# A change to a kernel

A Trainium2 kernel in raw Bass. Each change is traced through the code before it is run; then its result is given, and at the end why.

## The inputs

From the reference program:

~~~python
D_MODEL = 1024
BATCH = 1
SEQ = 512
DEPTH = 2
DEC_BATCH = 1
DEC_SEQ = 32
PAST_LEN = 512
CHUNK = 64
EPS = 1e-6
N_AB = (DEPTH + 1) // 2
N_C = DEPTH // 2
H_A = D_MODEL // 256
DK_A = 128
DV_A = 128
CONV_W = 4
A_QK = H_A * DK_A
A_V = H_A * DV_A
CONV_DIM = 2 * A_QK + A_V
H_B = D_MODEL // 256
HD_B = 128
B_W = H_B * HD_B
FOX_QBLK = 128
HQ_C = D_MODEL // 64
HKV_C = HQ_C // 4
G_C = HQ_C // HKV_C
HD_C = 64
WINDOW = 128
NB_C = WINDOW // CHUNK
H_X = 4
HD_X = 128
MEM_LEN = 256
D_FF = 4 * D_MODEL
AB_IN = CONV_DIM + A_V + 2 * H_A + 3 * B_W + H_B
AB_MIX = A_V + B_W
C_IN = (HQ_C + 2 * HKV_C) * HD_C
C_MIX = HQ_C * HD_C
kernel_name = 'hybrid_stream_gdn_fox_swa_step'
~~~

The reference program's inputs, by name, type and shape:

~~~text
x_prompt: float32 [1, 512, 1024]
mem_prompt: float32 [1, 256, 1024]
x_sample: float32 [1, 32, 1024]
state_gdn: float32 [1, 1, 4, 128, 128]
state_gdn_conv: float32 [1, 1, 3, 1536]
cache_fox_k: float32 [1, 1, 512, 4, 128]
cache_fox_v: float32 [1, 1, 512, 4, 128]
cache_fox_logf: float32 [1, 1, 512, 4]
cache_swa_k: float32 [1, 1, 128, 4, 64]
cache_swa_v: float32 [1, 1, 128, 4, 64]
cache_mem_k: float32 [2, 1, 256, 4, 128]
cache_mem_v: float32 [2, 1, 256, 4, 128]
g_mix: float32 [2, 1024]
w_in_ab: float32 [1, 1024, 3596]
conv_w_a: float32 [1, 4, 1536]
a_log_a: float32 [1, 4]
dt_bias_a: float32 [1, 4]
onorm_g_a: float32 [1, 128]
f_bias_b: float32 [1, 4]
w_out_ab: float32 [1, 1024, 1024]
w_in_c: float32 [1, 1024, 1536]
sinks_c: float32 [1, 16]
w_out_c: float32 [1, 1024, 1024]
g_mem: float32 [2, 1024]
w_xkv: float32 [2, 1024, 1024]
g_cross: float32 [2, 1024]
w_xq: float32 [2, 1024, 512]
w_xo: float32 [2, 512, 1024]
g_mlp: float32 [2, 1024]
w_up: float32 [2, 1024, 4096]
w_down: float32 [2, 4096, 1024]
g_final: float32 [1024]
~~~

## The kernel

This version passes the check below. Parts that the changes do not touch are left out, as marked.

~~~python
import concourse.bass as bass
from concourse import mybir
from contextlib import ExitStack
def build_program(nc, t):
    f32, f32r = mybir.dt.float32, mybir.dt.float32r
    ALU, ACT, AX = mybir.AluOpType, mybir.ActivationFunctionType, mybir.AxisListType
    D = t["x_prompt"].shape[2]
    NPT = t["x_prompt"].shape[1]
    NS = t["x_sample"].shape[1]
    N = NPT + NS
    HALF = N // 2
    KT = D // 128
    H = t["state_gdn"].shape[2]
    HD = 128
# ... lines 15 to 18 left out
    WIN = t["cache_swa_k"].shape[2]
# ... lines 20 to 24 left out
    TT = NPT // 128
    NTOK = TT + 1
    EPS = 1e-6
    BIG = 1e30
    TOK = [(j, 128 * j, 128) for j in range(TT)] + [(TT, NPT, NS)]
    UPAD = PAD + NPT + PAD + NS
    GATES = 3 * H
# ... lines 32 to 45 left out
    def last_tile(name):
        return DRAINED[name] + LIN[name][2] * LIN[name][3]
# ... lines 48 to 57 left out
    with ctx:
        def sem(name):
            return ctx.enter_context(nc.semaphore(name))
        cursor = [(nc.sbuf_base + 31) // 32 * 32]
        def place(name, shape, dt=f32, at=None):
            size = 4
            for n in shape[1:]:
                size *= n
            size = (size + 31) // 32 * 32
            if at is None:
                at = cursor[0]
                cursor[0] += size
            return nc.alloc_sbuf_tensor_at(name, shape, dt, offset=at)
# ... lines 71 to 79 left out
        rstd = place("rstd", [128, N])
# ... lines 81 to 83 left out
        sq = place("sq", [128, 2, N])
        probs3 = place("probs3", [128, 3, N], at=acc_at)
        probs4 = place("probs4", [128, 4, N], at=acc_at - 4 * N)
        ident = place("ident", [128, 128])
        ones = place("ones", [128, 128])
        upper_at = cursor[0]
        upper = place("upper", [128, NPT])
        chunk_upper = place("chunk_upper", [128, 128])
        chunk_later = place("chunk_later", [128, 128])
        chunk_mask = place("chunk_mask", [128, 128])
        chunk_rows = place("chunk_rows", [128, 2, 128])
# ... lines 95 to 106 left out
        eps_col = place("eps_col", [128, 1])
# ... lines 108 to 110 left out
        rs = place("rs", [128, 3, 2])
# ... lines 112 to 132 left out
        (ua, z, vb_f, kb_f, qb_f, vb_n, nF, PT0) = arena(
            ("ua", [128, NCONV, UPAD]), ("z", [128, H, N]),
            ("vb_f", [128, H, N]), ("kb_f", [128, H, N]), ("qb_f", [128, H, N]),
            ("vb_n", [128, NTOK, H * HD]), ("nF", [128, H, N]),
            ("PT0", [128, 2, 5 * 128]))
# ... lines 138 to 154 left out
        head_squares = place("head_squares", [128, 2, N], at=peak[0])
# ... lines 156 to 159 left out
        def region(at):
            end = [at]
            def more(name, shape, dt=f32):
                b = place(name, shape, dt, at=end[0])
# ... lines 164 to 166 left out
                end[0] += (size + 31) // 32 * 32
                return b
            return more, end
        more, end = region(gates_start)
        gates_raw = more("gates_raw", [128, NTOK, GATES])
# ... lines 172 to 177 stand in the diff
        LT, Tm, TmT, Xm = [[delta_buf(f"{n}{c}", [128, H, 64 if c < 2 else NS]) for c in range(3)]
                           for n in ("LT", "Tm", "TmT", "Xm")]
        BT = [delta_buf(f"BT{c}", [128, 2, H, 64 if c < 2 else NS]) for c in range(3)]
        dec = Xm
        AT = [delta_buf(f"AT{j}", [128, H, 64 if j < TT else NS]) for j in range(NTOK)]
        kd = [place(f"kd{j}", [128, H, 128], at=xh_at + 4 * H * 128 * j) for j in range(TT)] + [
            delta_buf("kd_s", [128, H, 128])]
        vbt = [place(f"vbt{j}", [128, H, 128], at=xl_at + 4 * H * 128 * j) for j in range(TT)] + [
            delta_buf("vbt_s", [128, H, 128])]
        um = [place(f"um{j}", [128, H, 128], at=xl_at + 4 * H * 128 * j) for j in range(TT)] + [
            delta_buf("um_s", [128, H, 128])]
        assert 4 * H * 128 * TT <= 4 * H * N
        kbe = [delta_buf(f"kbe{j}", [128, H, 128]) for j in range(NTOK)]
        wq = [place(f"wq{j}", [128, H, 256], at=stage_at + 4 * 2048 * (3 if j < 2 else 5) + 4 * H * 256 * (j % 2))
              for j in range(TT)] + [place("wq_s", [128, H, 2 * NS], at=stage_at + 4 * 2048 * 2)]
        assert 2 * H * 256 <= 2048
        grow = delta_buf("grow", [128, 2, H, 128])
# ... lines 195 to 201 stand in the diff
        head_ss = rs[:, 0:2, :].rearrange("p a b -> p (a b)")
        head_rr = rr[:, 0:2, :].rearrange("p a b -> p (a b)")
        assert delta_end[0] <= gates_start, (delta_end[0], gates_start)
# ... lines 205 to 208 left out
        kx_rows, vx_rows = mem_buf("kx_rows", [128, 2, H * HD]), mem_buf("vx_rows", [128, 2, H * HD])
# ... lines 210 to 240 left out
        LP = ctx.enter_context(nc.psum_tensor("LP", [128, 4, 512], f32))
        MP = ctx.enter_context(nc.psum_tensor("MP", [128, 4, 512], f32))
# ... lines 243 to 254 left out
        drained = sem("drained")
# ... lines 256 to 264 left out
        gate_pe, gate_act, gate_dve = sem("gate_pe"), sem("gate_act"), sem("gate_dve")
        conv_act, conv_dve = sem("conv_act"), sem("conv_dve")
        turn_pe, turn_act = sem("turn_pe"), sem("turn_act")
        sc_ready, nm_ready, ex_ready, rr_ready = sem("sc_ready"), sem("nm_ready"), sem("ex_ready"), sem("rr_ready")
        p_ready = sem("p_ready")
        tr_ready, pt_ready, o_ready, oh_ready, ol_ready = (sem("tr_ready"), sem("pt_ready"), sem("o_ready"),
                                                           sem("oh_ready"), sem("ol_ready"))
        inv_pe, inv_act, inv_dve, inv_pool = [[sem(f"inv_{e}{c}") for c in range(3)]
# ... lines 273 to 279 stand in the diff
        cross_loaded, cross_turned, cross_copied = sem("cross_loaded"), sem("cross_turned"), sem("cross_copied")
        swa_loaded, swa_stored = sem("swa_loaded"), sem("swa_stored")
# ... lines 282 to 288 left out
        y_scaled, y_turned, y_left, y_right, y_stored = (sem("y_scaled"), sem("y_turned"), sem("y_left"),
                                                         sem("y_right"), sem("y_stored"))
# ... lines 291 to 300 stand in the diff
                                                         sem("late_loaded"))
        stack_out, stack_copied = sem("stack_out"), sem("stack_copied")
# ... lines 303 to 305 left out
        UNITS, GROUP = [], {}
        def group(name, units):
            GROUP[name] = (len(UNITS), len(units))
# ... lines 309 to 318 left out
        def fox_units():
            out = []
            for h in range(H):
                hd = slice(h * HD, (h + 1) * HD)
                for j, a, P in TOK[:TT]:
                    o = (slice(None), H + h, slice(a, a + P))
                    out.append(unit(kind="fox", P=P, q=[qb_f[:, h, a:a + P]], keys=[[(kb_f[:, h, 0:a + P], a + P)]],
                                    bias=nF[:, h, :], PT=PT0,
# ... lines 327 to 329 left out
            out.insert(2, unit(kind="fox", P=H * NS, stack=H, q=[qb_f[:, h, NPT:N] for h in range(H)],
                               keys=[[(kpT[:, h, :], PAST), (kb_f[:, h, NPT:N], NS)] for h in range(H)],
                               bias=nF_s[:, :], PT=PT0,
# ... lines 333 to 335 left out
        def cross_units():
            out = []
            for h in range(0, H, 2):
                for j, a, P in TOK[:TT]:
# ... lines 340 to 342 left out
                    out.append(unit(kind="cross", h=h, P=P, q=[q_x[:, g, a:a + P] for g in (h, h + 1)],
                                    keys=[[(kvT[:, g, :], MEM)] for g in (h, h + 1)], scale=1.0,
                                    PT=PTX, v=vv, D=HD, hi=xh[o], lo=xl[o]))
# ... lines 346 to 373 left out
        STREAM = {0: 0, 1: 1, 2: 0, 3: 1, TT: 2}
        ROUND = {0: 0, 1: 0, 2: 1, 3: 1, TT: 0}
        WIDTH = {j: 64 if P == 128 else P for j, a, P in TOK}
# ... lines 377 to 395 left out
        def recurrence_order():
            def norm(name, j, h=0):
                return "norm", name, j, h
            behind = {}
            for j, n_ in zip(OUTS, OUTS[1:]):
# ... lines 401 to 412 stand in the diff
            out = []
            turns = [("turn",) + t for t in FIRST_TURNS]
            recs = recurrence_order()
            for r, tiles in enumerate(((0, 1, TT), (2, 3))):
                names = ["gram", "turns"] + [f"{w}{n}" for n in SIZES for w in ("x", "d")] + ["uw"]
                later = [x for x in recs if r and x[0][2] in (0, 1, TT)]
                for i, name in enumerate(names):
# ... lines 420 to 439 left out
        SUMS = ((128, slice(0, TT), 0), (NS, slice(TT, NTOK), 4 * H * TT))
# ... lines 441 to 448 left out
        FLIPPED = H // 2
        SPREAD = [h + FLIPPED * i for h in range(FLIPPED) for i in range(2)]
        def flips(at):
            straight, turned_ = slice(at, at + FLIPPED), slice(at + FLIPPED, at + H)
# ... lines 453 to 467 left out
        PIECES = 4
# ... lines 469 to 482 left out
        def _(sp):
# ... lines 484 to 566 left out
            for j in (TT - 1, TT):
                P, to = TOK[j][2], "p" if j < TT else "s"
# ... lines 569 to 689 left out
        def _(pe):
# ... lines 691 to 766 left out
            def attention(name, also=lambda i: None):
# ... lines 768 to 784 left out
                def turn(u):
                    U = UNITS[u]
                    P, G_ = U["P"], U["G"]
# ... lines 788 to 792 left out
                    for g in range(G_):
                        at = g * U["nk"]
                        for c, (n, _) in enumerate(U["v"]):
                            to = (c * G_ + g) * P
# ... lines 797 to 802 left out
                def values(u):
# ... lines 804 to 820 left out
                    for g in range(1 if shared else G_):
                        w = (G_ if shared else 1) * P
                        for c, (n, v) in enumerate(U["v"]):
                            at = (c * G_ + g) * P
                            mm = pe.matmul(MP[0:U["D"], 2 + u % 2, g * P:g * P + w], v[g],
                                           U["PT"][0:n, u % 2, at:at + w], start=(c == 0), stop=(c == last),
                                           skip_group_check=True)
# ... lines 828 to 900 left out
            def forget_sums():
                pe.wait_ge(gate_dve, GATE_LOGF)
                pe.wait_ge(gate_in, 16 * 3)
                for i, logf in enumerate((gates_raw[:, 0:TT, 2 * H:3 * H], lf_past[:, :, :])):
                    out = MP[:, 0, TT * H * i:TT * H * (i + 1)].rearrange("p (j h) -> p j h", h=H)
                    pe.matmul(out, upper[:, 0:128], logf, start=(i == 0), stop=False, skip_group_check=True)
                    for j in range(TT - 1):
                        pe.matmul(out[:, j + 1:TT, :], ones[:, :],
                                  logf[:, j:j + 1, :].to_broadcast([128, TT - 1 - j, H]), start=False, stop=False,
                                  skip_group_check=True)
# ... lines 911 to 913 left out
                pe.matmul(out, upper[0:NS, 0:NS], gates_raw[0:NS, TT, 2 * H:3 * H], start=False, stop=True,
                          skip_group_check=True).then_inc(forget_pe, 1)
# ... lines 916 to 918 left out
            pe.transpose(MP[0:2 * NCONV * PAD, 3, 0:128], conv_new[:, :, :, :].rearrange("p a i f -> p (a i f)"),
                         ident[:, :]).then_inc(conv_turned, 1)
            def forget_rows():
                pe.wait_ge(forget_act, 1)
                pe.wait_ge(gate_act, 3)
# ... lines 924 to 941 left out
            pe.wait_ge(drained, last_tile("in_b"))
            pe.wait_ge(turn_act, 2 * NTOK)
            def forget_rows_sample():
# ... lines 945 to 949 left out
                for h in range(H):
                    own = forget[0:NS, 2 * TT * H + h:2 * TT * H + h + 1].to_broadcast([NS, NS])
                    mm = pe.matmul(LP[NS * h:NS * h + NS, 3, 0:NS], own, ident[0:NS, 0:NS], start=True, stop=True,
                                   skip_group_check=True)
                mm.then_inc(rows_pe, 1)
            def delta_sums(i):
                f = (i - 2) // 2
                if i == -1:
                    forget_rows_sample()
# ... lines 959 to 989 stand in the diff
                if use:
                    pe.wait_ge(turn_used, use)
                for h in range(H):
                    if kind == "w":
                        p = chunks_of(j)[1]
                        mm = pe.matmul(MP[:, 0, h * 64:h * 64 + 64], kbe[j][p, h, :], TmT[STREAM[j]][p, h, :],
                                       start=True, stop=True, skip_group_check=True)
                    elif kind == "g":
                        mm = pe.matmul(MP[:, 0, h * P:h * P + P], gates[0:P, j, H + h:H + h + 1].to_broadcast([P, 128]),
                                       chunk_upper[0:P, 0:P], start=True, stop=True, skip_group_check=True)
                    elif kind == "o":
                        if h == 0:
                            pe.wait_ge(norm_mul, OUTS.index(j) + 1)
                        to = 2 * (h % FLIPPED) + h // FLIPPED if j < TT else h
# ... lines 1004 to 1008 left out
            def inverse(name, j):
                _, a, P = TOK[j]
                s, r, C = STREAM[j], ROUND[j], WIDTH[j]
                b0, b1, w, parts = inv_bank(j, 0), inv_bank(j, 1), H * C, chunks_of(j)
# ... lines 1013 to 1017 left out
                def mm_(out, lhsT, rhs, start=True, stop=True):
                    return pe.matmul(out, lhsT, rhs, start=start, stop=stop, skip_group_check=True)
                def each():
                    return [(h, p) for h in range(H) for p in parts]
                def each_crossed():
                    return [(h, p, to) for h in range(H) for p, to in crossed(j)]
                if name == "gram":
# ... lines 1025 to 1027 left out
                    for p in parts:
                        m = chunk_mask[p, p].rearrange("p (o n) -> p o n", o=1).to_broadcast([C, H, C])
                        mm_(b0[p, 0:w].rearrange("p (h n) -> p h n", h=H), ident[p, p], m, stop=False)
# ... lines 1031 to 1045 stand in the diff
                        pe.wait_ge(sum_act, 1)
                        keep_busy(6, MP[:, 1, :])
                    dve_at("gram")
                    for h, p, to in each_crossed():
                        mm = mm_(b1[to, h * C:h * C + C], TmT[s][p, h, :], ident[p, p])
                    mm.then_inc(inv_pe[s], 1)
                elif name[0] == "x":
# ... lines 1053 to 1075 left out
                else:
                    dve_at(f"dtt{sizes[-1]}")
                    pe.wait_ge(turn_used, max(TURNS.index(("k", j)), TURNS.index(("v", j))) + 1)
                    for h, c in [(h, c) for h in range(H) for c in range(len(parts))]:
                        p, to = home_rows(j, h, c), 128 * out_slot(j, h, c)
# ... lines 1081 to 1084 left out
            def recurrence(name, j, c):
# ... lines 1086 to 1088 left out
                if name == "ws":
# ... lines 1090 to 1101 left out
                    if j < TT:
                        for h in SPREAD:
                            half, to = home(h, c), 128 * (h % FLIPPED)
# ... lines 1105 to 1109 left out
                        for h in SPREAD:
                            half, to = home(h, c), 128 * (h % FLIPPED)
# ... lines 1112 to 1124 left out
                elif j < TT:
                    for h in SPREAD:
                        p, to = home_rows(j, h, c), 128 * (h % FLIPPED)
# ... lines 1128 to 1360 left out
        def _(act):
# ... lines 1362 to 1453 left out
            for name in ("g_mix", "g_cross", "g_mlp", "g_final", "g_mem"):
                g = t[name]
                rows_ = KT * (g.shape[0] if len(g.shape) > 1 else 1)
# ... lines 1457 to 1512 left out
            def gate_chain():
                act.wait_ge(gate_dve, 4)
                act.activation(gates_all[:, :, :], gates_all[:, :, :], ACT.Exp).then_inc(gate_act, 1)
                act.activation(gate_par[:, 0, :], gate_par[:, 0, :], ACT.Exp).then_inc(gate_act, 1)
                act.wait_ge(gate_act, 5)
                act.activation(gates_all[:, :, :], gates_all[:, :, :], ACT.Ln, bias=one_col[:, :]).then_inc(gate_act, 1)
# ... lines 1519 to 1521 left out
                inst.then_inc(gate_act, 1)
# ... lines 1523 to 1525 left out
            for T in range(NCONV):
# ... lines 1527 to 1536 left out
                if T == 6:
                    for h in range(H):
                        act.wait_ge(rows_pe, h + 1)
                        act.copy(nF[:, h, 0:NPT], MP[:, h, :]).then_inc(rows_act, 1)
                if T == 7:
                    for j, a, P in TOK:
                        row = k_out[j][:, :] if j < TT else k_out_s[:, :]
                        act.wait_ge(turn_pe, j + 1)
                        act.copy(row, MP[0:P, j % 4, :]).then_inc(turn_act, 1)
# ... lines 1546 to 1550 left out
                if T == 9:
                    for j, a, P in TOK:
                        act.wait_ge(turn_pe, NTOK + j + 1)
                        act.copy(vb_n[0:P, j, :], MP[0:P, (NTOK + j) % 4, :]).then_inc(turn_act, 1)
                if T == 4:
                    act.wait_ge(conv_turned, 1)
                    act.copy(conv_newT[:, :], MP[0:2 * NCONV * PAD, 3, 0:128]).then_inc(conv_out, 1)
# ... lines 1558 to 1560 left out
                        store(t[o][0, 0].rearrange("i (f p) -> (i f) p", p=128), conv_newT[R * s:R * s + R, :])
            act.wait_ge(stored, 16 * STORES[0])
            for c in range(PAST // 128):
# ... lines 1564 to 1585 stand in the diff
                        act.wait_ge(head_sum, f - 1)
                    if f == 0:
                        act.wait_ge(conv_act, NCONV + 1)
                    act.activation(head_squares[:, f % 2, :], ua[:, f, 0:N], ACT.Square).then_inc(head_sq, 1)
            attention("fox", delta_rstds)
            act.wait_ge(ol_ready, sum(GROUP["fox"]))
# ... lines 1592 to 1612 stand in the diff
                use = TURNS.index((kind, j))
                if kind in ("k", "o"):
                    return
                act.wait_ge(turn_done, use + 1)
                if kind == "v":
                    for h in range(H):
                        inst = act.activation(vbt[j][0:P, h, :], MP[0:P, 0, 128 * h:128 * h + 128], ACT.Copy,
                                              scale=gates[0:P, j, h:h + 1])
# ... lines 1621 to 1631 left out
            def inverse(name, j):
                _, a, P = TOK[j]
                s, r, C = STREAM[j], ROUND[j], WIDTH[j]
                b0, b1, w = inv_bank(j, 0), inv_bank(j, 1), H * C
# ... lines 1636 to 1662 left out
            def norm(name, j, h):
                _, a, P = TOK[j]
                n_ = OUTS.index(j)
                if name == "sq":
                    if h == 0 and n_:
                        act.wait_ge(norm_rs, n_)
                    if j == TT or h % FLIPPED == 0:
                        act.wait_ge(rec_act, CHUNKS.index((j, h // FLIPPED if j < TT else 0)) + 1)
                    unread = um[0] if j == TT - 1 else kd[j]
                    inst = act.activation(unread[0:P, h, :], o_rows[j][0:P, h, :], ACT.Square,
                                          accum_out=head_ss[0:P, h:h + 1])
# ... lines 1674 to 1682 stand in the diff
                    act.activation(head_rr[0:P, :], head_ss[0:P, :], ACT.Exp, scale=-0.5).then_inc(norm_rs, 1)
                elif name == "hi":
                    act.wait_ge(turn_used, TURNS.index(("o", j)) + 1)
                    act.copy(y_split[:, 0:H, a:a + P], z[:, :, a:a + P]).then_inc(head_hi, 1)
            for what in DELTA:
                if what == ("inv", "x16", 0):
                    act.wait_ge(w_loaded[0], 16 * (LIN["out0"][0] // 2 + 1))
                    act.copy(wh[0][:, 1024:2048], stage[0][:, 1024:2048]).then_inc(fox_hi, 1)
                if what == ("rec", "ws", 2, 0):
                    act.wait_ge(rec_pe, 1)
                    act.copy(wh[0][:, 0:1024], stage[0][:, 0:1024]).then_inc(w_hi, 1)
# ... lines 1694 to 1699 left out
            def layer_end(l):
                act.wait_ge(stored, 16 * STORES[0])
                for T in range(KT):
# ... lines 1703 to 1705 left out
                    if T == 1:
# ... lines 1707 to 1713 left out
                        act.activation(mem_rs[:, :], mem_rs[:, :], ACT.Exp, scale=-0.5).then_inc(mem_act, 1)
# ... lines 1715 to 1800 left out
            def window_attention():
                def exps(u):
# ... lines 1803 to 1809 left out
                    for g in range(4 if j < TT else 1):
                        inst = act.activation(pq[u % 3][:, g, 0:w], sA[:, s, g, 0:w], ACT.Exp,
                                              bias=nm_q[:, s, g:g + 1], scale=-1.0, accum_out=rs_q[:, s, g:g + 1])
# ... lines 1813 to 1853 left out
            for P, part in ((128, slice(0, TT)), (NS, slice(TT, NTOK))):
                step(act.activation(token_rstd[0:P, part], MP[0:P, 0, part], ACT.Ln, bias=eps_col[0:P, :],
                                    scale=1.0 / D))
# ... lines 1857 to 1867 left out
        def _(dve):
# ... lines 1869 to 2014 left out
            def gate_chain():
# ... lines 2016 to 2030 left out
                dve.wait_ge(gate_act, 6)
# ... lines 2032 to 2051 left out
            for f in range(NCONV):
# ... lines 2053 to 2055 left out
                if f < 2 * H:
                    dve.tensor_tensor(two((kb_f, vb_f)[f // H][:, f % H, :]), banks(f), two(rstd[:, :]), ALU.mult
                                      ).then_inc(drained, 1)
                else:
                    dve.scalar_tensor_tensor(out=two(qb_f[:, f % H, :]), in0=banks(f), scalar=HD ** -0.5,
                                             in1=two(rstd[:, :]), op0=ALU.mult, op1=ALU.mult).then_inc(drained, 1)
# ... lines 2062 to 2064 left out
                    attention_masks()
            def delta_scales(i):
                if i == 1:
# ... lines 2068 to 2089 stand in the diff
                if kind == "k":
                    dve.wait_ge(turn_done, use + 1)
                    kn = MP[0:P, 0, :].rearrange("p (h n) -> p h n", h=H)
                    def over(at):
                        return gsm[0:P, j, at:at + 4].rearrange("p (h o) -> p h o", o=1).to_broadcast([P, H, 128])
                    dve.tensor_tensor(kbe[j][0:P, :, :], kn, over(12), ALU.mult)
                    dve.tensor_tensor(kd[j][0:P, :, :], kn, over(8), ALU.mult).then_inc(turn_used, 1)
                elif kind == "o":
                    dve.wait_ge(turn_done, use + 1)
                    if j < TT:
                        o_ = MP[:, 0, :].rearrange("p (s n) -> p s n", s=2)
                        parts = [(z[:, 0:2, a:a + 64], o_[:, :, 0:64]), (z[:, 0:2, a + 64:a + P], o_[:, :, 192:256]),
                                 (z[:, 2:4, a:a + P], o_[:, :, 64:192])]
                    else:
                        parts = [(z[:, :, a:a + P], MP[:, 0, 0:H * P].rearrange("p (h n) -> p h n", h=H))]
# ... lines 2105 to 2108 left out
                elif kind == "g":
# ... lines 2110 to 2113 left out
                    C = P // 2 if j < TT else P
                    dve.tensor_tensor(wq[j][:, :, C:C + P], qT, grow[:, GROWS.index(j) % 2, :, 0:P], ALU.mult
                                      ).then_inc(grow_used, 1)
            def inverse(name, j):
                _, a, P = TOK[j]
                s, r, C = STREAM[j], ROUND[j], WIDTH[j]
                b0, b1, w, sizes = inv_bank(j, 0), inv_bank(j, 1), H * C, sizes_of(j)
# ... lines 2121 to 2125 left out
                if name == "gram":
# ... lines 2127 to 2130 left out
                    dve.tensor_tensor(LT_, LT_, heads(b0, w), ALU.mult).then_inc(inv_dve[s], 1)
# ... lines 2132 to 2134 left out
                    dve.tensor_tensor(TmT_, over(chunk_ident[0:P, 0:C]), TmT_, ALU.subtract).then_inc(inv_dve[s], 1)
                elif name[0] == "d":
                    k = sizes.index(int(name[1:]))
                    names = [f"dt{sizes[k]}"] if k < len(sizes) - 1 else []
                    for step_ in names + [f"dtt{sizes[k]}"]:
                        dve.wait_ge(inv_pe[s], count_of(INV_PE[s], step_, r))
                        if step_[:3] == "dtt":
                            dve.wait_ge(inv_dve[s], count_of(INV_DVE[s], f"dtt{sizes[k - 1]}" if k else "gram", r))
                            dve.tensor_tensor(TmT_, TmT_, heads(b1, 0), ALU.subtract).then_inc(inv_dve[s], 1)
                        else:
# ... lines 2145 to 2147 left out
                            dve.tensor_tensor(T_, T_, heads(b0, w), ALU.subtract).then_inc(inv_dve[s], 1)
            def recurrence(name, j, c):
                q, p = CHUNKS.index((j, c)), chunks_of(j)[c]
                old, new = (2, 3) if j == TT else (c, 1 - c)
                if name == "ws":
                    dve.wait_ge(rec_pe, 3 * q + 1)
                    if j < TT:
                        dve.tensor_tensor(vnew[:, 0:2, :], um[j][:, 2 * c:2 * c + 2, :],
                                          w_bank.rearrange("p (s n) -> p s n", s=2),
                                          ALU.subtract).then_inc(rec_dve, 1)
                    else:
                        dve.tensor_tensor(vnew[p, :, :], um[j][p, :, :],
                                          sample_bank[p, :].rearrange("p (h n) -> p h n", h=H),
                                          ALU.subtract).then_inc(rec_dve, 1)
                elif name == "ds":
                    dve.wait_ge(rec_pe, 3 * q + 2)
                    for h in range(H):
                        inst = dve.scalar_tensor_tensor(out=S[:, new, h, :], in0=S[:, old, h, :],
                                                        scalar=eg[:, j, c, h:h + 1],
                                                        in1=update_bank(h), op0=ALU.mult, op1=ALU.add)
                    inst.then_inc(rec_dve, 1)
# ... lines 2169 to 2175 stand in the diff
                                      ALU.mult).then_inc(norm_mul, 1)
                elif name == "lo":
                    dve.wait_ge(head_hi, n_ + 1)
                    dve.tensor_tensor(y_split[:, H:2 * H, a:a + P], z[:, :, a:a + P],
                                      y_split[:, 0:H, a:a + P].bitcast(f32), ALU.subtract).then_inc(low_done, 1)
            for what in DELTA:
                {"inv": inverse, "turn": turn_in, "rec": recurrence, "norm": norm}[what[0]](*what[1:])
            def layer_end(l):
                for T in range(KT):
# ... lines 2185 to 2193 left out
                    for k in MEM_PARTS.get(T, ()):
                        dve.wait_ge(mem_act, (KT + 1) * l + k + 2)
                        at = MEM * (k // 4)
                        dve.scalar_tensor_tensor(out=ml[:, k, :], in0=MP[:, k % 4, at:at + MEM],
                                                 scalar=gain(7 + l, k), in1=mh[:, k, :].bitcast(f32),
                                                 op0=ALU.mult, op1=ALU.subtract).then_inc(mem_dve, 1)
                accumulate(3 * l + 1, KT - 1)
                t0 = LIN[f"mem{l}"][1]
                for T in range(KT):
                    dve.wait_ge(product_done, t0 + T + 1)
                    dve.tensor_copy(kvT[:, T, :], LP[:, 2 * (T % 2), 0:MEM]).then_inc(drained, 1)
# ... lines 2205 to 2207 left out
                for m in range(H):
                    dve.wait_ge(product_done, t0 + m + 1)
                    dve.scalar_tensor_tensor(out=two(q_x[:, m, :]), in0=banks(m), scalar=HD ** -0.5,
                                             in1=two(rstd[:, :]), op0=ALU.mult, op1=ALU.mult).then_inc(drained, 1)
# ... lines 2212 to 2365 left out
def kernel(**inputs):
# ... lines 2367 to 2391 left out
    for name, shape in outs:
        t[f"o_{name}"] = nc.dram_tensor(f"o_{name}", shape, _mybir.dt.float32, kind="ExternalOutput").ap()
# ... lines 2394 to 2396 left out
~~~

## The check

Each version is built for the chip and then run in the instruction-level simulator with its race detector on. The run must end, and the outputs must be finite and agree with the reference within bounds. A version can fail by a data race, a semaphore race, a deadlock, NaN or inf, wrong values, a read of memory that it has not written, or a refusal by the build. The simulator fills memory that was never written with NaN and refuses most reads of bytes that still belong to an earlier tile. The race detector takes semaphore waits and drains, with what follows from them, as order. Queue order serves between TensorE's matmuls and transposes, except in the row-tile case below; on another engine it does not order a compute instruction's write after an earlier compute instruction's read, whatever the distance. It also counts as data races, when nothing orders them, two engines on one PSUM bank and 32-partition quadrant, reads included; two matmuls from different row tiles of one tiling mode into one bank and quadrant; and two Pool instructions in which different Q7 cores both read or both write the same 16 partitions, the cores being counted from each operand's start partition. A wait on an engine's compute instruction covers its earlier compute instructions. Most reads of SBUF or PSUM bytes last written under another tensor's name are refused, padding included.

## Change 1, to the kernel above

~~~diff
--- before.py
+++ after.py
@@ -172,6 +172,7 @@
         gate_tmp = more("gate_tmp", [128, NTOK, GATES])
         gates_all = more("gates_all", [128, NTOK, GATES])
         gates = gate_tmp
+        pick = place("pick", [128, 4 * H], at=end[0] - 4 * NTOK * GATES)
         lf_past = more("lf_past", [128, PAST // 128, H])
         peak[0] = max(peak[0], end[0])
         delta_buf, delta_end = region(delta_at)
@@ -195,7 +196,10 @@
         vnew = delta_buf("vnew", [128, H, 128])
         S = delta_buf("S", [128, 4, H, 128])
         gsm = delta_buf("gsm", [128, NTOK, 16])
-        neg_g = delta_buf("neg_g", [128, NTOK, H])
+        neg_key = delta_buf("neg_key", [128, NTOK, H])
+        key_beta = delta_buf("key_beta", [128, NTOK, H])
+        norm_eps = delta_buf("norm_eps", [128, NTOK, H])
+        head_ln, head_scale = [delta_buf(n_, [128, NTOK, 2 * H]) for n_ in ("head_ln", "head_scale")]
         eg = delta_buf("eg", [128, NTOK, 2, H])
         o_rows = [ua[:, 2 * H:3 * H, 128 * j:128 * j + 128] for j in range(TT)] + [um[TT][:, :, :]]
         y_split = place("y_split", [128, 2 * H, UPAD], f32r, at=ARENA)
@@ -273,7 +277,7 @@
                                               for e in ("pe", "act", "dve", "pool")]
         rec_pe, rec_act, rec_dve = sem("rec_pe"), sem("rec_act"), sem("rec_dve")
         sum_pe, sum_act, sum_dve = sem("sum_pe"), sem("sum_act"), sem("sum_dve")
-        neg_ready = sem("neg_ready")
+        neg_ready, beta_ready, scale_ready = sem("neg_ready"), sem("beta_ready"), sem("scale_ready")
         turn_done, turn_used, grow_used = sem("turn_done"), sem("turn_used"), sem("grow_used")
         s_loaded = sem("s_loaded")
         mem_loaded, mem_act, mem_dve, mem_pe = sem("mem_loaded"), sem("mem_act"), sem("mem_dve"), sem("mem_pe")
@@ -291,10 +295,12 @@
         arena_free = sem("arena_free")
         rows_pe, rows_act = sem("rows_pe"), sem("rows_act")
         forget_pe, forget_act, mask_ready = sem("forget_pe"), sem("forget_act"), sem("mask_ready")
-        head_sq, head_sum, head_ln, head_exp, head_mul = (sem("head_sq"), sem("head_sum"), sem("head_ln"),
-                                                          sem("head_exp"), sem("head_mul"))
+        head_sq, head_sum, head_rows, head_turned = (sem("head_sq"), sem("head_sum"), sem("head_rows"),
+                                                     sem("head_turned"))
+        head_logs, head_exp, pick_ready = sem("head_logs"), sem("head_exp"), sem("pick_ready")
         head_hi = sem("head_hi")
         norm_sq, norm_ln, norm_rs, norm_mul = sem("norm_sq"), sem("norm_ln"), sem("norm_rs"), sem("norm_mul")
+        norm_mean = sem("norm_mean")
         gate_in, vpast_in = sem("gate_in"), sem("vpast_in")
         kpast_in, conv_turned, conv_out = sem("kpast_in"), sem("conv_turned"), sem("conv_out")
         first_loaded, first_hi, first_lo, late_loaded = (sem("first_loaded"), sem("first_hi"), sem("first_lo"),
@@ -401,12 +407,13 @@
                 last = ("ws", n_ + 1, 0) if n_ + 1 < TT else ("o", n_, 1)
                 for where, items in (((("ws", n_, 0)), [norm("sq", j, 0), norm("sq", j, 1)]),
                                      (("ds", n_, 0), [norm("sq", j, 2), norm("sq", j, 3)]),
-                                     (("o", n_, 0), [norm("rs", j)]), (("ws", n_, 1), [norm("mul", j)]),
+                                     (("o", n_, 0), [norm("mean", j), norm("rs", j)]), (("ws", n_, 1), [norm("mul", j)]),
                                      (("ds", n_, 1), [("turn", "o", j), norm("hi", j)]), (last, [norm("lo", j)])):
                     behind.setdefault(where, []).extend(items)
             j = TT - 1
             behind["o", j, 0] += [norm("sq", j, 0), norm("sq", j, 1)]
-            behind["o", j, 1] += [norm("sq", j, 2), norm("sq", j, 3), norm("rs", j), norm("mul", j), ("turn", "o", j),
+            behind["o", j, 1] += [norm("sq", j, 2), norm("sq", j, 3), norm("mean", j), norm("rs", j), norm("mul", j),
+                                  ("turn", "o", j),
                                   norm("hi", j), norm("lo", j)]
             return [[("rec", name, j, c)] + behind.get((name, j, c), []) for j, c in CHUNKS for name in ("ws", "ds", "o")]
         def delta_order():
@@ -959,31 +966,40 @@
                 if i == 0:
                     pe.wait_ge(rows_act, H + 1)
                     pe.wait_ge(turn_act, 2 * NTOK + PAST // 128)
+                if i == GROUP["fox"][1] - 1:
+                    pe.wait_ge(nm_ready, i)
+                    pe.wait_ge(gate_act, 7)
+                    for P, part, at in SUMS:
+                        n_ = H * (part.stop - part.start)
+                        sums = [chunk_upper[0:P, 0:P], chunk_later[0:P, 0:P], chunk_rows[0:P, 0, :],
+                                chunk_rows[0:P, 1, :]]
+                        for m_, m in enumerate(sums[:3 if P < 128 else 4]):
+                            mm = pe.matmul(LP[0:P if m_ < 2 else 128, 1, at + n_ * m_:at + n_ * m_ + n_], m,
+                                           gates[0:P, part, H:2 * H], start=True, stop=True, skip_group_check=True)
+                    mm.then_inc(sum_pe, 1)
+                if i == GROUP["fox"][1] + 1:
+                    pe.wait_ge(head_rows, 1)
+                    pe.wait_ge(nm_ready, sum(GROUP["fox"]))
+                    for j, a, P in TOK:
+                        mm = pe.transpose(LP[0:P, 0, 2 * H * j:2 * H * (j + 1)], rstd[0:2 * H, a:a + P],
+                                          ident[0:2 * H, 0:2 * H])
+                    mm.then_inc(head_turned, 1)
                 if i % 2 or not 0 <= f < 2 * H:
                     return
                 if f == 0:
                     pe.wait_ge(nm_ready, 3)
+                    pe.wait_ge(pick_ready, 2)
                 pe.wait_ge(head_sq, f + 1)
-                if f:
-                    pe.wait_ge(head_ln, f)
                 for half, (a, b) in enumerate(TOKENS):
-                    mm = pe.matmul(LP[:, 2 + half, 0:HALF], ones[:, :], head_squares[:, f % 2, a:b],
-                                   start=True, stop=True)
+                    mm = pe.matmul(LP[0:2 * H, 2 + half, 0:HALF], pick[:, 2 * H - 1 - f:4 * H - 1 - f],
+                                   head_squares[:, f % 2, a:b], start=(f == 0), stop=(f == 2 * H - 1),
+                                   skip_group_check=True)
                 mm.then_inc(head_sum, 1)
             attention("fox", delta_sums)
-            pe.wait_ge(head_ln, 2 * H)
             pe.wait_ge(ol_ready, sum(GROUP["fox"]))
-            pe.wait_ge(head_mul, 2 * H)
             pe.wait_ge(conv_act, NCONV + 1)
-            pe.wait_ge(gate_act, 7)
-            for P, part, at in SUMS:
-                n_ = H * (part.stop - part.start)
-                sums = [chunk_upper[0:P, 0:P], chunk_later[0:P, 0:P], chunk_rows[0:P, 0, :], chunk_rows[0:P, 1, :]]
-                for i, m in enumerate(sums[:3 if P < 128 else 4]):
-                    mm = pe.matmul(MP[0:P if i < 2 else 128, 1, at + n_ * i:at + n_ * i + n_], m,
-                                   gates[0:P, part, H:2 * H], start=True, stop=True, skip_group_check=True)
-            mm.then_inc(sum_pe, 1)
-            pe.wait_ge(neg_ready, 1)
+            pe.wait_ge(sum_act, 1)
+            pe.wait_ge(head_exp, 1)
             def turn_in(kind, j):
                 _, a, P = TOK[j]
                 use = TURNS.index((kind, j))
@@ -1031,15 +1047,18 @@
                     for h, p in each():
                         mm_(b0[p, h * C:h * C + C], gates[p, j, H + h:H + h + 1].to_broadcast([C, C]),
                             chunk_upper[p, p], start=False, stop=False)
-                    for p in parts:
-                        g4 = neg_g[p, j, :].rearrange("p (h o) -> p h o", o=1).to_broadcast([C, H, C])
-                        mm_(b0[p, 0:w].rearrange("p (h n) -> p h n", h=H), chunk_upper[p, p], g4, start=False)
-                    for h, p in each():
-                        mm_(b0[p, w + h * C:w + h * C + C], gates[p, j, h:h + 1].to_broadcast([C, C]), ident[p, p])
                     for h, p in each():
                         cols_ = slice(a + p.start, a + p.stop)
                         out = b1[p, 0:2 * w].rearrange("p (t h n) -> p t h n", t=2, h=H)[:, :, h, :]
-                        mm = mm_(out, ua[:, H + h, cols_], ua[:, h:H + h + 1:H, cols_])
+                        mm_(out, ua[:, H + h, cols_], ua[:, h:H + h + 1:H, cols_])
+                    pe.wait_ge(neg_ready, 1)
+                    for p in parts:
+                        g4 = neg_key[p, j, :].rearrange("p (h o) -> p h o", o=1).to_broadcast([C, H, C])
+                        mm_(b0[p, 0:w].rearrange("p (h n) -> p h n", h=H), ident[p, p], g4, start=False)
+                    pe.wait_ge(beta_ready, 1)
+                    for h, p in each():
+                        mm = mm_(b0[p, w + h * C:w + h * C + C], key_beta[p, j, h:h + 1].to_broadcast([C, C]),
+                                 ident[p, p])
                     mm.then_inc(inv_pe[s], 1)
                 elif name == "turns":
                     if j == 0:
@@ -1564,22 +1583,44 @@
                 act.wait_ge(turn_pe, 2 * NTOK + c + 1)
                 act.copy(kpT[:, :, 128 * c:128 * c + 128],
                          MP[:, (2 * NTOK + c) % 4, :].rearrange("p (h n) -> p h n", h=H)).then_inc(turn_act, 1)
+            def gate_sums():
+                act.wait_ge(sum_pe, 1)
+                for P, part, at in SUMS:
+                    nt = part.stop - part.start
+                    def sums(rows_, i, k):
+                        return LP[0:rows_, 1, at + H * nt * i:at + H * nt * (i + k)].rearrange("p (t j h) -> p t j h",
+                                                                                             t=k, h=H)
+                    act.activation(gsm[0:P, part, 4:12].rearrange("p j (t h) -> p t j h", t=2), sums(P, 0, 2), ACT.Exp)
+                    if P < 128:
+                        inst = act.activation(eg[:, part, 0, :], sums(128, 2, 1)[:, 0, :, :], ACT.Exp)
+                    else:
+                        act.activation(eg[:, part, :, 0:FLIPPED].rearrange("p j c h -> p c j h"),
+                                       sums(128, 2, 2)[:, :, :, 0:FLIPPED], ACT.Exp)
+                        for c in range(2):
+                            act.activation(eg[:, part, c, FLIPPED:H], sums(128, 3 - c, 1)[:, 0, :, FLIPPED:H], ACT.Exp)
+                inst.then_inc(sum_act, 1)
             def delta_rstds(i):
                 if i == 0:
                     act.wait_ge(rows_pe, H + 1)
                     act.copy(nF_s[:, 0:PAST], LP[:, 2, :])
                     act.copy(nF_s[:, PAST:N], LP[:, 3, 0:NS]).then_inc(rows_act, 1)
-                f = (i - 3) // 2
-                if i % 2 and 0 <= f < 2 * H:
-                    act.wait_ge(head_sum, f + 1)
-                    if f:
-                        act.wait_ge(head_mul, f)
-                    else:
-                        act.wait_ge(drained, last_tile("in_b"))
-                    act.activation(rstd[:, :].rearrange("p (a n) -> p a n", a=2), LP[:, 2:4, 0:HALF], ACT.Ln,
-                                   bias=eps_col[:, :]).then_inc(head_ln, 1)
-                    act.wait_ge(head_ln, f + 1)
-                    act.activation(rstd[:, :], rstd[:, :], ACT.Exp, scale=-0.5).then_inc(head_exp, 1)
+                if i == GROUP["fox"][1]:
+                    act.wait_ge(head_sum, 2 * H)
+                    act.wait_ge(drained, last_tile("in_b"))
+                    act.copy(rstd[0:2 * H, :].rearrange("p (a n) -> p a n", a=2), LP[0:2 * H, 2:4, 0:HALF]
+                             ).then_inc(head_rows, 1)
+                if i == GROUP["fox"][1] + 1:
+                    gate_sums()
+                if i == GROUP["fox"][1] + 2:
+                    act.wait_ge(head_turned, 1)
+                    for P, part in ((128, slice(0, TT)), (NS, slice(TT, NTOK))):
+                        turned_ = LP[0:P, 0, 2 * H * part.start:2 * H * part.stop].rearrange("p (j f) -> p j f", f=2 * H)
+                        inst = act.activation(head_ln[0:P, part, :], turned_, ACT.Ln, bias=eps_col[0:P, :])
+                    inst.then_inc(head_logs, 1)
+                    act.wait_ge(head_logs, 1)
+                    for P, part in ((128, slice(0, TT)), (NS, slice(TT, NTOK))):
+                        inst = act.activation(head_scale[0:P, part, :], head_ln[0:P, part, :], ACT.Exp, scale=-0.5)
+                    inst.then_inc(head_exp, 1)
                 f = i // 2
                 if i % 2 == 0 and f < 2 * H:
                     if f >= 2:
@@ -1592,21 +1633,6 @@
             act.wait_ge(v_stored, 16 * NTOK)
             act.wait_ge(stored, 16 * STORES[0])
             act.dma_start(S[:, 2, :, :], t["state_gdn"][0, 0].rearrange("h k v -> k h v")).then_inc(s_loaded, 16)
-            act.wait_ge(sum_pe, 1)
-            for P, part, at in SUMS:
-                nt = part.stop - part.start
-                def sums(rows_, i, k):
-                    return MP[0:rows_, 1, at + H * nt * i:at + H * nt * (i + k)].rearrange("p (t j h) -> p t j h",
-                                                                                         t=k, h=H)
-                act.activation(gsm[0:P, part, 4:12].rearrange("p j (t h) -> p t j h", t=2), sums(P, 0, 2), ACT.Exp)
-                if P < 128:
-                    inst = act.activation(eg[:, part, 0, :], sums(128, 2, 1)[:, 0, :, :], ACT.Exp)
-                else:
-                    act.activation(eg[:, part, :, 0:FLIPPED].rearrange("p j c h -> p c j h"),
-                                   sums(128, 2, 2)[:, :, :, 0:FLIPPED], ACT.Exp)
-                    for c in range(2):
-                        act.activation(eg[:, part, c, FLIPPED:H], sums(128, 3 - c, 1)[:, 0, :, FLIPPED:H], ACT.Exp)
-            inst.then_inc(sum_act, 1)
             act.wait_ge(sum_act, 1)
             def turn_in(kind, j):
                 _, a, P = TOK[j]
@@ -1674,9 +1700,8 @@
                     if h == H - 1:
                         inst.then_inc(norm_sq, 1)
                 elif name == "rs":
-                    act.wait_ge(norm_sq, n_ + 1)
-                    act.activation(head_ss[0:P, :], head_ss[0:P, :], ACT.Ln, bias=eps_col[0:P, :], scale=1.0 / HD
-                                   ).then_inc(norm_ln, 1)
+                    act.wait_ge(norm_mean, n_ + 1)
+                    act.activation(head_ss[0:P, :], head_ss[0:P, :], ACT.Ln).then_inc(norm_ln, 1)
                     act.wait_ge(norm_ln, n_ + 1)
                     if n_:
                         act.wait_ge(norm_mul, n_)
@@ -2068,22 +2093,34 @@
                     dve.wait_ge(rows_act, H + 1)
                     dve.tensor_tensor(nF_s[:, PAST:N], nF_s[:, PAST:N], sample_mask[:, :], ALU.add).then_inc(mask_ready, 1)
                     dve.wait_ge(mask_ready, 1)
-                f = (i - 4) // 2
-                if i % 2 == 0 and 0 <= f < 2 * H:
-                    dve.wait_ge(head_exp, f + 1)
-                    dve.scalar_tensor_tensor(out=ua[:, f, 0:N], in0=ua[:, f, 0:N], in1=rstd[:, :],
-                                             scalar=HD ** -0.5 if f < H else 1.0, op0=ALU.mult, op1=ALU.mult
-                                             ).then_inc(head_mul, 1)
+                    dve.memset(pick[:, :], 0.0).then_inc(pick_ready, 1)
+                    dve.wait_ge(pick_ready, 1)
+                    dve.memset(pick[:, 2 * H - 1:2 * H], 1.0).then_inc(pick_ready, 1)
             dve.wait_ge(turn_act, 2 * NTOK + 1)
             attention("fox", delta_scales)
-            dve.wait_ge(gate_act, 7)
-            dve.tensor_scalar(neg_g[:, :, :], gates[:, :, H:2 * H], -1.0, None, ALU.mult).then_inc(neg_ready, 1)
+            dve.wait_ge(sum_act, 1)
+            dve.wait_ge(head_logs, 1)
+            def columns(rows_, i, part, at):
+                nt = part.stop - part.start
+                return LP[0:rows_, 1, at + H * nt * i:at + H * nt * (i + 1)].rearrange("p (j h) -> p j h", h=H)
+            for P, part, at in SUMS:
+                inst = dve.scalar_tensor_tensor(out=neg_key[0:P, part, :], in0=head_ln[0:P, part, H:2 * H], scalar=-0.5,
+                                                in1=columns(P, 0, part, at), op0=ALU.mult, op1=ALU.subtract)
+            inst.then_inc(neg_ready, 1)
+            dve.wait_ge(head_exp, 1)
+            for P, part, at in SUMS:
+                inst = dve.tensor_tensor(key_beta[0:P, part, :], gates[0:P, part, 0:H], head_scale[0:P, part, H:2 * H],
+                                         ALU.mult)
+            inst.then_inc(beta_ready, 1)
+            dve.wait_ge(beta_ready, 1)
+            for P, part, at in SUMS:
+                dve.tensor_tensor(gsm[0:P, part, 12:16], key_beta[0:P, part, :], gsm[0:P, part, 4:8], ALU.mult)
+                dve.tensor_tensor(gsm[0:P, part, 8:12], head_scale[0:P, part, H:2 * H], gsm[0:P, part, 8:12], ALU.mult)
+                squares_ = LP[0:P, 0, 2 * H * part.start:2 * H * part.stop].rearrange("p (j f) -> p j f", f=2 * H)
+                inst = dve.tensor_scalar(norm_eps[0:P, part, :], squares_[:, :, 0:H], EPS, EPS * HD, ALU.add, ALU.mult)
+            inst.then_inc(scale_ready, 1)
             dve.memset(S[:, 0, :, :], 0.0).then_inc(s_zero, 1)
-            dve.wait_ge(sum_act, 1)
-            for P, part in ((128, slice(0, TT)), (NS, slice(TT, NTOK))):
-                inst = dve.tensor_tensor(gsm[0:P, part, 12:16], gates[0:P, part, 0:H], gsm[0:P, part, 4:8], ALU.mult)
-            inst.then_inc(sum_dve, 1)
-            dve.wait_ge(sum_dve, 1)
+            dve.wait_ge(scale_ready, 1)
             def turn_in(kind, j):
                 _, a, P = TOK[j]
                 use = TURNS.index((kind, j))
@@ -2169,7 +2206,11 @@
             def norm(name, j, h):
                 _, a, P = TOK[j]
                 n_ = OUTS.index(j)
-                if name == "mul":
+                if name == "mean":
+                    dve.wait_ge(norm_sq, n_ + 1)
+                    dve.scalar_tensor_tensor(out=head_ss[0:P, :], in0=head_ss[0:P, :], scalar=1.0 / HD,
+                                             in1=norm_eps[0:P, j, :], op0=ALU.mult, op1=ALU.add).then_inc(norm_mean, 1)
+                elif name == "mul":
                     dve.wait_ge(norm_rs, n_ + 1)
                     dve.tensor_tensor(o_rows[j][0:P, :, :], o_rows[j][0:P, :, :],
                                       head_rr[0:P, :].rearrange("p (h o) -> p h o", o=1).to_broadcast([P, H, 128]),
~~~

### Trace

1. Hunks in order.
 - `pick` is placed inside the bytes of `gates_all`.
 - `neg_g` is replaced by `neg_key`, `key_beta`, `norm_eps`, `head_ln`, `head_scale`.
 - Semaphores `head_ln` and `head_mul` go. `head_rows`, `head_turned`, `head_logs`, `pick_ready`, `beta_ready`, `scale_ready`, `norm_mean` come.
 - A `norm("mean", j)` item precedes each `rs`.
 - PE: the gate sums move to LP bank 1 at i=16, head sums accumulate in LP[0:8, 2:4], and transposes go to LP bank 0 at i=18.
 - `gram` takes `neg_key` and `key_beta`.
 - ACT: `gate_sums` moves into fox, and `rstd` rows are copied, then Ln and Exp per token.
 - DVE: the in-place scaling of `ua` goes, and small per-token tables are built.

2. `pick`. `gates_all` is 5*12*4 = 240 bytes, padded to 256, so `end[0] - 240` is its start plus 16. `pick` takes bytes 16 to 80, inside it. Is `gates_all` still live? DVE memsets at i=1 after `dve.wait_ge(rows_act, H + 1)`, a copy that ACT issues after its gate chain. `gates` is `gate_tmp`, another buffer. DVE's own earlier reads of `gates_all` lie in left-out lines; the `GATE_LOGF` wait on PE ahead of the rows plausibly covers them. The two memsets are separated by `pick_ready` 1, and PE waits for 2. No fault in the printed lines.

3. Head sums. For f=0 the slice is `pick[:, 7:15]`, whose one-column 7 is position 0. For f=3 it is 4:12, position 3. For f=7 it is 0:8, position 7. Row f of LP[0:8] therefore receives head f, and the other rows get zero added. `start=(f == 0)` clears the bank's `has_written` bits over quadrant 0, and later trips add, as the Trainium skill's PSUM page states for `first_mm`. Does another start hit banks 2 and 3 meanwhile? The old code kept each sum there until ACT read it on the next trip, and the stacked unit is finished by `nm_ready` 3. The printed lines show no intruder.

4. Fox has 16+1 = 17 units, so the new branches sit at i=16 and 18 on PE and i=17, 18, 19 on ACT. The old hooks had work up to i=16 on PE, 17 on ACT and 18 on DVE. Whether `also` is called at 18 on PE and 19 on ACT is decided in the left-out body of `attention`. If so, the chain is PE 16, ACT 17 (`head_sum` 8), PE 18 (`head_rows`), ACT 19 (`head_turned`), with no cycle of its own.

5. LP banks 0 and 1. At i=16 PE waits `nm_ready` 16 and writes bank 1. At i=18 it waits `nm_ready` 17 and writes bank 0. If scores alternate by unit, both are free. ACT reads bank 1 in `gate_sums`; DVE follows after `sum_act`. DVE reads bank 0 (`squares_`) after `head_exp`. PE never waits `scale_ready`, and starts `gram` after `ol_ready`, `conv_act`, `sum_act` and `head_exp`. Would a `gram` bank be LP 0 or 1 while DVE still reads? `neg_ready` and `beta_ready` come only near the end of the first gram. `inv_bank` is left out, so this remains an open possible race, not a finding.

6. `rstd`. ACT waits `drained` for `in_b`, then writes rows 0:8 under the same name, and PE transposes them after `head_rows`. K=8 output lands on 128 or 32 partitions. Closed by those waits. `gsm`, `eg` and `head_ln` are now written before fox ends. ACT has waited `sum_pe`, covering PE's earlier work, but some of the region's earlier tenants are in left-out lines.

7. Gram algebra. The exponent at [m, n] is cum_n from the broadcast gates plus `neg_key` at row m = -0.5 ln(sq_m + eps) - cum_m, through `ident`. So raw key m gets its scale. The second part gives `key_beta` at n. The raw product therefore receives both key scales, and the query block receives only the key scale. `kbe` uses columns 12:16 = beta·scale·exp(cum) and `kd` uses scale·exp(later). The state stays right; the output lacks only the query factor s = HD^-0.5/sqrt(sq_q + EPS).

8. Recovering s. The norm needs o/sqrt(mean + EPS/s²), and EPS/s² = EPS·HD·(sq_q + EPS). `tensor_scalar(..., EPS, EPS * HD, ALU.add, ALU.mult)` gives exactly that, per token row and per true head. `mean` adds `norm_eps[0:P, j, :]` to `head_ss[0:P, :]` elementwise. Is column h of `head_ss` a head?

9. For j < TT it is not. `um[j][:, 2 * c:2 * c + 2, :]` spans all 128 partitions, so a slot is 2c + h%2 and the row half carries the rest. The recurrence's `to = 128 * (h % FLIPPED)` with `home_rows(j, h, c)` agrees, and `sq` waits on chunk `h // FLIPPED` for slot h. The unpacking after the turn shows it directly: block 0 columns 0:64 go to head 0's first 64 tokens, columns 64:192 go to z head 2, and 192:256 go to head 0's second half. So slot 0 holds head 0 in rows 0:64 and head 2 in rows 64:128. Slot 2 holds head 2 in rows 0:64 and head 0 in rows 64:128.

10. Test on numbers: j=0, row 70, slot 0 holds head 2. It receives `norm_eps[70, 0, 0]`, head 0's query sum. Slot 2, row 70 holds head 0 and receives head 2's term. Slots 1 and 3 swap heads 1 and 3 likewise. Rows 0:64 match, and so does the sample tile, where slots are heads. Previously `eps_col` was one constant, so the packing did not matter. Half the prompt rows now get another head's query norm in the epsilon term.

11. Size of the error. The term is relative to the mean square of raw o. With s restored, it is EPS=1e-6 scaled by the ratio of two heads' query sums, against mean(o²). With small normalised outputs (the factor 128^-0.5 is in them) mean(o²) may be about 1e-5 to 1e-4, giving errors from about 0.1% to several percent on early or weak rows. The hi/lo split of `y_split` suggests the bounds are tight. The check's bounds and the input scales are not printed.

12. `mean` synchronisation: DVE waits `norm_sq`, writes `head_ss`, and ACT waits `norm_mean`. The next tile's `sq` waits `norm_rs`. Both sides are ordered. The five buffers add 512 bytes less the 96 padded bytes of `neg_g`; the total cannot be formed.

13. Weighing. The one fault fixed by printed lines is the head mix in `norm_eps` against slot-packed `head_ss`, which gives finite but wrong values; only its visibility against the bounds is uncertain. Open behind it are DVE's reads of LP 0/1 against the first gram and the extent of the `also` loops. The forecast is wrong values, with a fair chance that the small epsilon hides the mix.

Verdict before the run: it gives wrong values (chance of passing: 45 in 100).

### Result

The version was refused by the build.

~~~text
AssertionError: SBUF tensor pick_122 offset=229008 not aligned to 32
  line 2435, in kernel: build_program(nc, t)
  line 175, in build_program: pick = place("pick", [128, 4 * H], at=end[0] - 4 * NTOK * GATES)
  line 70, in place: return nc.alloc_sbuf_tensor_at(name, shape, dt, offset=at)
~~~

## Trying a fix

The message refuses `pick` because its offset 229008 is not a multiple of 32: 229008 = 32 * 7156 + 16. The line that change 1 added steps back from `end[0]` by `4 * NTOK * GATES`, which is 4 * 5 * 12 = 240 bytes. `more`, however, advanced `end[0]` by the size rounded up to 32, so `gates_all` took 256 bytes and `end[0]` is 229248. Its start is 228992; `pick` lands 16 bytes behind it. Step 2 counted these 16 bytes but did not hold them against the alignment. The repair must step back by the rounded size. That puts `pick` on the start of `gates_all`, where its 64 bytes still fit, and takes no new space. The other buffers that the change adds go through `delta_buf`, which rounds.

~~~diff
--- before.py
+++ after.py
@@ -173,5 +173,5 @@
         gates_all = more("gates_all", [128, NTOK, GATES])
         gates = gate_tmp
-        pick = place("pick", [128, 4 * H], at=end[0] - 4 * NTOK * GATES)
+        pick = place("pick", [128, 4 * H], at=end[0] - (4 * NTOK * GATES + 31) // 32 * 32)
         lf_past = more("lf_past", [128, PAST // 128, H])
         peak[0] = max(peak[0], end[0])
~~~

The offset becomes 228992, which is 32 * 7156, so the placement is accepted, and bytes 0 to 64 of `gates_all` hold `pick` without touching `lf_past`. The refusal came before anything was run, so later faults may show: the `delta_end` total, the DVE reads of LP banks 0 and 1 beside the first `gram`, and the head mix of `norm_eps` in rows 64 to 127. The last is real in the code but scaled by EPS, and may stay within the bounds. Chance of passing: 62 in 100.

The patched version failed with a data race.

~~~text
PsumBankConflict: PSUM bank conflict (core 0): DVE READ(LP) and the earlier PE WRITE(LP) both use PSUM bank 0, partitions 0-31, and nothing orders them: the earlier instruction is PE instruction #1781 and engine DVE is only synchronized with PE instructions through #1772. Two engines may not access one 2048-byte PSUM bank within the same 32-partition quadrant at the same time, reads included and whether or not their bytes overlap (here partitions 0-63 on PE and 0-127 on DVE): the bank is one single-ported RAM per partition and the hardware does not arbitrate. On trn2 the NEFF runs to completion and NRT reports TRAINIUM_NC_ERROR_TYPE_PSUM_COLLISION (NRT_EXEC_COMPLETED_WITH_ERR, code 1004), a colliding read can return corrupted data and a colliding Activation or DVE write is mostly dropped; measured for every pairing of a PE write, an Activation read or write and a DVE read or write in one block, clean across quadrants and across banks. Order the two with a semaphore wait, or put them on different banks. (neuron-cc's scheduler fences such pairs, in a pass concourse does not run; Tile s
~~~

### A second try, on top of the first

The first fault is gone; the build no longer refuses `pick`, and another fault that it hid shows. DVE reads LP bank 0 on partitions 0-127, which fits `squares_` for `norm_eps`, while the unordered PE write #1781 covers partitions 0-63, likely the first `gram`. DVE is ordered only behind #1772. Change 1 lets PE go on after `sum_act` and `head_exp`, yet `squares_` is read after `head_exp` as well, and `scale_ready` is awaited by DVE alone. The `neg_key` read of bank 1 has the same gap, since `neg_ready` is awaited inside `gram`. PE must wait for `scale_ready` before any `gram`; that covers both banks. The head mix of step 9 is mended too: in rows 64 to 127, `norm_eps` must swap its head halves.

~~~diff
--- before.py
+++ after.py
@@ -1001,4 +1001,5 @@
             pe.wait_ge(sum_act, 1)
             pe.wait_ge(head_exp, 1)
+            pe.wait_ge(scale_ready, 1)
             def turn_in(kind, j):
                 _, a, P = TOK[j]
@@ -2118,5 +2119,10 @@
                 dve.tensor_tensor(gsm[0:P, part, 8:12], head_scale[0:P, part, H:2 * H], gsm[0:P, part, 8:12], ALU.mult)
                 squares_ = LP[0:P, 0, 2 * H * part.start:2 * H * part.stop].rearrange("p (j f) -> p j f", f=2 * H)
-                inst = dve.tensor_scalar(norm_eps[0:P, part, :], squares_[:, :, 0:H], EPS, EPS * HD, ALU.add, ALU.mult)
+                packed = [(slice(0, P), slice(0, H), slice(0, H))] if P < 128 else [
+                    (slice(0, 64), slice(0, H), slice(0, H)), (slice(64, P), slice(0, FLIPPED), slice(FLIPPED, H)),
+                    (slice(64, P), slice(FLIPPED, H), slice(0, FLIPPED))]
+                for rows_, to, of in packed:
+                    inst = dve.tensor_scalar(norm_eps[rows_, part, to], squares_[rows_, :, of], EPS, EPS * HD,
+                                             ALU.add, ALU.mult)
             inst.then_inc(scale_ready, 1)
             dve.memset(S[:, 0, :, :], 0.0).then_inc(s_zero, 1)
~~~

DVE raises `scale_ready` after its last read of LP banks 0 and 1, and nothing before that increment waits for a `gram`, so the wait adds no cycle. The swap assumes that `gates` and `ua` keep the turned heads with their 64-row halves exchanged, as the `3 - c` in `eg` suggests; then the right sum stands on the same partition. Left are hazards in left-out lines and an error in that layout, which only the small epsilon term would feel. Chance of passing: 77 in 100.

The patched version passed the check.

The runs confirm the alignment fault and the bank 0 race; with both mended the check passes, though not on a chip. As DVE's instructions stand, no earlier signal would do, since `scale_ready` is raised by the last `squares_` read itself. The patch gives up the overlap of `gram` with `key_beta` and the `gsm` products; moving the `squares_` reads ahead of these, with a signal of their own, would keep it. The bank 1 gap guessed at the left-out `inv_bank`; the head swap, inferred from the layout, was not tested alone.

## Why change 1 failed

The 32-byte rule is the allocator's, as its message shows; the Trainium skill's SBUF page asks only for a multiple of the element size. Before the change, rounded sizes and hand-written steps that are multiples of 32 kept starts aligned.

For the second fault, that skill's PSUM page has two engines kept apart by bank and quadrant, whatever the bytes. The old wait for `neg_ready` put PE behind all earlier DVE work, and the printed DVE work between that signal and the first `turn_in`, the memset of `S` and the `gsm` product, read no PSUM.

On a chip. The build refuses this version, so no program exists and nothing reaches a chip.

The trace in hindsight. Step 2 computed the deciding number and passed over it: it asked only whether `gates_all` is still live, not whether `nc.alloc_sbuf_tensor_at(name, shape, dt, offset=at)` accepts such a start. The code gave the sign: `cursor` starts at `(nc.sbuf_base + 31) // 32 * 32`, and both `place` and `more` round every size up to 32. `probs4` also counts back by an unrounded size, `4 * N`, but that is 4 * 544 = 2176 = 32 * 68. Step 2's "No fault in the printed lines" and step 13's "The one fault fixed by printed lines" are therefore wrong, and the forecast of wrong values names the wrong kind of failure.

Step 5 saw the second fault and left it open: PE never waited for `scale_ready`, and DVE still read LP bank 0. The first try's run turned that into a finding for bank 0; for bank 1 no run showed it.

Step 12 is loose. The three [128, NTOK, H] buffers take 96 bytes each and the two double-width ones 160 each, 608 in all. Less 96 for `neg_g`, the growth is 512 net, so the subtraction was counted twice.

The head mix of steps 9 and 10 was not judged by a run: the first try stopped at the race, and the patched version swaps the halves in rows 64 to 127. Whether the bounds would have shown the mix stays open.

To carry over. When a buffer is placed by hand at an offset counted back from an allocator's end, take the offset modulo the 32 bytes to which that allocator rounds, and subtract the padded size of what lies between. When a wait is replaced, check that the waits that remain still put the next write to a PSUM bank behind every other engine's last access, read or write, to that bank in the same quadrants.
